# A change to a kernel

A Trainium2 kernel in raw Bass. Each change is traced through the code before it is run; then its result is given, and at the end why.

## The inputs

From the reference program:

~~~python
D_MODEL = 1024
BATCH = 1
SEQ = 256
DEPTH = 2
DEC_BATCH = 1
DEC_SEQ = 32
PAST_LEN = 128
CHUNK = 64
CONV_W = 4
EPS = 1e-6
N_AB_LAYERS = (DEPTH + 1) // 2
N_C_LAYERS = DEPTH // 2
SSD_HEADS = 16
SSD_HEAD_DIM = 64
SSD_INNER = SSD_HEADS * SSD_HEAD_DIM
SSD_GROUPS = 2
SSD_STATE = 128
SSD_CONV_DIM = SSD_INNER + 2 * SSD_GROUPS * SSD_STATE
GDN_K_HEADS = 4
GDN_V_HEADS = 8
GDN_K_DIM = 128
GDN_V_DIM = 128
GDN_CONV_DIM = 2 * GDN_K_HEADS * GDN_K_DIM + GDN_V_HEADS * GDN_V_DIM
AB_IN_DIM = SSD_INNER + SSD_CONV_DIM + SSD_HEADS + GDN_CONV_DIM + GDN_V_HEADS * GDN_V_DIM + 2 * GDN_V_HEADS
AB_MIX_DIM = SSD_INNER + GDN_V_HEADS * GDN_V_DIM
HGRN_HEADS = 8
HGRN_K_DIM = 128
HGRN_V_DIM = 128
HGRN_IN_DIM = HGRN_HEADS * (2 * HGRN_K_DIM + 2 * HGRN_V_DIM)
HGRN_BLOCK = 16
MOE_GROUPS = 4
MOE_EXPERTS_PER_GROUP = 8
MOE_EXPERTS = MOE_GROUPS * MOE_EXPERTS_PER_GROUP
MOE_TOP_K = 2
MOE_D_EXPERT = 512
MOE_ROWS = 128
~~~

The reference program's inputs, by name, type and shape:

~~~text
x_prompt: float32 [1, 256, 1024]
x_sample: float32 [1, 32, 1024]
state_ssd: float32 [1, 1, 16, 64, 128]
state_ssd_conv: float32 [1, 1, 3, 1536]
state_gdn: float32 [1, 1, 8, 128, 128]
state_gdn_conv: float32 [1, 1, 3, 2048]
state_hgrn: float32 [1, 1, 8, 128, 128]
norm_mix: float32 [2, 1024]
norm_ffn: float32 [2, 1024]
norm_final: float32 [1024]
w_in_ab: float32 [1, 1024, 5664]
ssd_conv_w: float32 [1, 4, 1536]
ssd_conv_b: float32 [1, 1536]
ssd_dt_bias: float32 [1, 16]
ssd_a_log: float32 [1, 16]
ssd_d: float32 [1, 16]
ssd_norm: float32 [1, 1024]
gdn_conv_w: float32 [1, 4, 2048]
gdn_dt_bias: float32 [1, 8]
gdn_a_log: float32 [1, 8]
gdn_norm: float32 [1, 128]
w_out_ab: float32 [1, 2048, 1024]
w_in_c: float32 [1, 1024, 4096]
hgrn_lb_logits: float32 [2, 1024]
hgrn_norm: float32 [1, 128]
w_out_c: float32 [1, 1024, 1024]
moe_w_group: float32 [2, 1024, 4]
moe_w_router: float32 [2, 1024, 32]
moe_w_gate: float32 [2, 32, 1024, 512]
moe_w_up: float32 [2, 32, 1024, 512]
moe_w_down: float32 [2, 32, 512, 1024]
~~~

## The kernel

This version passes the check below. Parts that the changes do not touch are left out, as marked.

~~~python
import concourse.bass as bass
from concourse import mybir
from contextlib import ExitStack
D_MODEL = 1024
SEQ, DEC_SEQ = 256, 32
TOK = SEQ + DEC_SEQ
P = 128
KD = D_MODEL // P
TILES = 3
LEN = [P, P, DEC_SEQ]
AT = [0, P, 2 * P]
CONV_W = 4
TAPS = CONV_W - 1
XW = TOK + TAPS
AX = [0, P, SEQ + TAPS]
# ... lines 16 to 18 left out
XBC_TILES, QKV_TILES = 12, 16
CONV_TILES = XBC_TILES + QKV_TILES
GDN_HEADS = 8
Z_TILES = 16
LEVELS = [1, 2, 4, 8, 16, 32, 64]
HEADS = 8
SCAL = SSD_HEADS + GDN_HEADS
GROUP = 512
AB_GROUPS = (CONV_TILES + Z_TILES) * P // GROUP
C_GROUPS = 4 * D_MODEL // GROUP
EXPERTS, E_PER, D_EXP = 32, 8, 512
KE = D_EXP // P
SLOTS = 32
# ... lines 32 to 34 left out
EXTRA_QUADS = -(-((2 * TOK - 1) // SLOTS) // QUAD)
# ... lines 36 to 38 left out
HEAD_ROUNDS = [(0, 3), (3, 6), (6, 8)]
AT_SMALL, AT_DECAY, AT_QUERY, AT_KEY = 4, 8, 20, 24
Z_BEFORE, Z_AFTER = [2, 1, 1, 2, 1, 2], [1, 2, 2, 1, 1, 0]
SUB = 32
INNER = 5
INVERSE = [(0, 0), (0, 1), (0, 2), (1, 0), (0, 3), (0, 4), (1, 1), (0, 5), (1, 2), (2, 0), (0, 6), (1, 3), (1, 4), (2, 1),
           (1, 5), (2, 2), (1, 6), (2, 3), (2, 4)]
# ... lines 46 to 51 stand in the diff
RT_WORDS = 1440
COLS = EXPERTS + EXTRA
QCOLS = COLS // QUAD
C_ID, C_ONES, C_TRIU, C_STRIU, C_MASK = 0, P, 2 * P, 3 * P, 4 * P
C_IOTA = C_MASK + len(LEVELS) * P
C_VAL = C_IOTA + P
C_SCAN = C_VAL + TILES
C_EPS = C_SCAN + TOK
C_EPSQ = C_EPS + 1
C_END = C_EPSQ + 1
V_NORM, V_CONV, V_BIAS = 0, 4 * KD, 4 * KD + CONV_TILES * CONV_W
V_D = V_BIAS + CONV_TILES
# ... lines 64 to 67 left out
V_END = V_LB + 2 * HEADS
R_BIAS, R_ALOG, R_END = 0, SCAL, 2 * SCAL
def build(nc, ins, outs):
    F, I32, U32 = mybir.dt.float32, mybir.dt.int32, mybir.dt.uint32
    ACT, ALU, AX_X = mybir.ActivationFunctionType, mybir.AluOpType, mybir.AxisListType.X
    xn_dram = nc.dram_tensor("xn_rows", [TOK, D_MODEL], F, kind="Internal").ap()
    wg_dram = ins["wg"].rearrange("l e (p k) f -> (l e) p (k f)", p=P)
    wu_dram = ins["wu"].rearrange("l e (p k) f -> (l e) p (k f)", p=P)
    wd_dram = ins["wd"].rearrange("l e (k p) f -> (l e) p k f", p=P)
    ctx = ExitStack()
    with ctx:
# ... lines 79 to 84 left out
        uT = sb("uT", [P, KD, TOK])
# ... lines 86 to 88 left out
        wsm = sb("wsm", [P, KD, 32])
        wrt = sb("wrt", [P, 2, KD, 36])
        ss = sb("ss", [P, 5, TILES])
        rstd = sb("rstd", [P, 5, TILES])
        ps = ctx.enter_context(nc.psum_tensor("ps", [P, 8, 512], F))
        ARENA = 37900
        arena = sb("arena", [P, ARENA])
        def at(off, *dims):
            n = 1
            for d in dims:
                n *= d
            assert off + n <= ARENA, (off, dims)
            flat = arena[:, off:off + n]
            if len(dims) == 1:
                return flat
            names = ["a", "b", "c", "d"][:len(dims)]
            return flat.rearrange("p (" + " ".join(names) + ") -> p " + " ".join(names),
                                  **dict(zip(names[1:], dims[1:])))
        def bank(b, *dims, n=1):
            flat = ps[:, b:b + n, :].rearrange("p a b -> p (a b)")
            size = 1
            for d in dims:
                size *= d
            names = ["a", "b", "c"][:len(dims)]
            if len(dims) == 1:
                return flat[:, 0:size]
            return flat[:, 0:size].rearrange("p (" + " ".join(names) + ") -> p " + " ".join(names),
                                             **dict(zip(names[1:], dims[1:])))
        def inv_bank(i):
            return bank(i, 2 * 8, SUB)
        ident = con[:, C_ID:C_ID + P]
# ... lines 120 to 137 left out
        XC = take(cur, ARENA, CONV_TILES, XW)
# ... lines 139 to 151 left out
        HT = [cat[:, 8:16, :].rearrange("p a b -> p (a b)")[:, 1024 * q:1024 * (q + 1)].rearrange("p (a b) -> p a b", a=2)
# ... lines 153 to 156 left out
        GS = [take(cur, STAGE, 8, P) for _ in range(2)]
# ... lines 158 to 167 left out
        w_first = at(RING, KD, GROUP)
# ... lines 169 to 178 left out
        def in_uT_early(*dims):
# ... lines 180 to 184 left out
            assert gcur[0] <= KD * TOK
# ... lines 186 to 190 left out
        conv_st = sb("conv_st", [P, CONV_TILES, TAPS])
        conv_new = sb("conv_new", [P, 2, CONV_TILES, TAPS])
# ... lines 193 to 204 left out
        hq, hk, hg, hv, hz = [take(cur, ARENA, HEADS, TOK) for _ in range(5)]
        in_hE = cur[0]
        hE, hQ0, hK0, hA0, hVt, hKt, hEq = [take(cur, ARENA, 8, P) for _ in range(7)]
        hcat = take(cur, ARENA, HEADS, TOK)
        hD = [take(cur, ARENA, 8, P) for _ in range(2)]
        hR = [take(cur, ARENA, 8, P) for _ in range(2)]
        xn_tile = [xn[:, q, :].rearrange("p (a b) -> p a b", a=8) for q in range(TILES)]
        cvt_flat = cvt[:, :, :].rearrange("p a b -> p (a b)")
        hA = [hA0, xn_tile[0], cvt_flat[:, 0:8 * DEC_SEQ].rearrange("p (a b) -> p a b", a=8)]
# ... lines 214 to 220 stand in the diff
        bases = [RING, 2 * EXPERT, 0]
        wgb = [at(o, KD, D_EXP) for o in bases]
        wub = [at(o + KD * D_EXP, KD, D_EXP) for o in bases]
        wdb = [at(o + 2 * KD * D_EXP, KE, D_MODEL) for o in bases]
        final_w = at(0, D_MODEL)
        uT_flat = uT[:, :, :].rearrange("p a b -> p (a b)")
        ucur = [0]
        def in_uT(*dims):
# ... lines 229 to 233 left out
            assert ucur[0] <= KD * TOK
            flat = uT_flat[:, off:off + n]
            return flat if len(dims) == 1 else flat.rearrange("p (a b) -> p a b", a=dims[0])
        in_uT(TOK)
        OPm, OBm, OBg = in_uT(6, SLOTS), in_uT(6, COLS), in_uT(6, COLS)
        ucur = [0]
        tokens = in_uT(TOK)
        xT0 = in_uT(KD, P)
        hid, sg = in_uT(H2), in_uT(H2)
        hidT = in_uT(2, 2 * SLOTS)
        weight = in_uT(TOK)
        xg = xn[:, 0, :]
        xT = [xT0, xn[:, 1, :].rearrange("p (a b) -> p a b", a=KD)]
# ... lines 247 to 274 left out
        cmp = at(3 * EXPERT, EXTRA, 32)
# ... lines 276 to 288 left out
        rs1 = at(in_hE, 4, XW)
        S = {}
# ... lines 291 to 319 left out
        def _(sp):
            sp.dma_start(h[:, 0:2, :], ins["xp"].rearrange("(t p) d -> p t d", p=P)).then_inc(S["x_loaded"], 16)
            sp.dma_start(h[0:DEC_SEQ, 2, :], ins["xs"]).then_inc(S["x_loaded"], 16)
            sp.dma_start(con[:, :], ins["con"]).then_inc(S["consts_loaded"], 16)
            sp.dma_start(vec[:, :], ins["vec"]).then_inc(S["consts_loaded"], 16)
            sp.dma_start(conv_st[:, :, :], ins["conv_st"]).then_inc(S["hist_loaded"], 16)
            def load_ring(src, groups, first, evac_base, after_first):
                for g in range(groups):
                    if g == 1:
                        after_first()
                    if g >= 3:
                        sp.wait_ge(S["proj_ps"], evac_base + 4 * (g - 2))
                    n = first + g
                    sp.dma_start(ring[g % 3].rearrange("p a b -> p (a b)"), src[g]).then_inc(S[f"ring{g % 3}"], 16)
            def small_loads():
                sp.dma_start(row[:, :], ins["row"].to_broadcast([P, R_END])).then_inc(S["small_loaded"], 16)
                sp.dma_start(wsm[:, :, :], ins["wsm"]).then_inc(S["small_loaded"], 16)
                sp.dma_start(wrt[:, :, :, :], ins["wrt"]).then_inc(S["small_loaded"], 16)
            load_ring(ins["wA"], AB_GROUPS, 0, 0, small_loads)
            sp.wait_ge(S["conv_new_ready"], 2)
            sp.dma_start(s_load, ins["st_ssd"].rearrange("(c q) n -> q c n", q=P)).then_inc(S["state_in"], 16)
# ... lines 341 to 346 left out
            sp.dma_start(GS[1], ins["st_gdn"].rearrange("h k v -> k h v")).then_inc(S["state_loaded"], 16)
            def load_rows(dst, src, g, done):
                sp.dma_start(dst.rearrange("p a b -> p (a b)").rearrange("p (c d) -> p c d", c=4),
                             src[g * 4 * P:(g + 1) * 4 * P, :].rearrange("(c p) d -> p c d", p=P)).then_inc(done, 16)
# ... lines 351 to 357 left out
            load_rows(w_first, ins["w_out_ab"], 0, S["out_loaded0"])
            store_state(0, "gdn_p")
            sp.wait_ge(S["gdn_o"], TILES)
            load_rows(ring[1], ins["w_out_ab"], 1, S["out_loaded1"])
            load_rows(ring[2], ins["w_out_ab"], 2, S["out_loaded2"])
            store_state(1, "gdn_s")
            sp.wait_ge(S["states_out"], 16 * 6)
            load_rows(ring[0], ins["w_out_ab"], 3, S["out_loaded0"])
            def load_expert(s, e, free, signals, names=("wg", "wu", "wd")):
                for buf, w, name, done in ((wgb, wg_dram, "wg", "gu_ps"), (wub, wu_dram, "wu", "gu_ps"),
# ... lines 368 to 372 left out
                    if name == "wd":
                        src, dst = w[bass.ds(e, 1)].rearrange("a p k f -> p (a k) f"), buf[s]
                    else:
                        src, dst = w[bass.ds(e, 1)].rearrange("a p f -> p (a f)"), buf[s].rearrange("p a b -> p (a b)")
                    sp.dma_start(dst, src).then_inc(signals[name], 16)
            slots = [{n: S[f"{n}{s}"] for n in ("wg", "wu", "wd")} for s in range(BUFFERS)]
            def store_rows(l):
                for i in range(TILES):
                    sp.wait_ge(S["xn_ready"], (2 * l + 1) * TILES + i + 1)
                    sp.dma_start(xn_dram[AT[i]:AT[i] + LEN[i], :], xn[0:LEN[i], i, :]).then_inc(S["xn_stored"], 16)
# ... lines 383 to 408 left out
            load_expert(2, 2, None, slots[2], ("wg",))
            def first_groups():
                for g in range(3):
                    sp.dma_start(ring[g].rearrange("p a b -> p (a b)"), ins["wC"][g]).then_inc(S[f"ring{g}"], 16)
            def final_loads():
                sp.dma_start(final_w, ins["final"].to_broadcast([P, D_MODEL])).then_inc(S["final_loaded"], 16)
            moe_loads(0, first_groups)
# ... lines 416 to 423 stand in the diff
                sp.wait_ge(S["hg_upd"], 2 + n)
                sp.dma_start(outs[name].rearrange("h k v -> k h v"), hS[n]).then_inc(S["states_out"], 16)
            sp.wait_ge(S["states_out"], 16 * 8)
            load_expert(2, EXPERTS + 2, None, slots[2], ("wd",))
            sp.wait_ge(S["cat_ready"], 6)
            load_expert(0, EXPERTS, None, slots[0])
            load_expert(1, EXPERTS + 1, None, slots[1], ("wg",))
# ... lines 431 to 436 left out
            for i in range(TILES):
                sp.wait_ge(S["xn_ready"], 4 * TILES + i + 1)
                dst = outs["y_p"][AT[i]:AT[i] + P, :] if i < 2 else outs["y_s"]
                sp.dma_start(dst, xn[0:LEN[i], i, :]).then_inc(S["y_out"], 16)
            sp.wait_ge(S["y_out"], 16 * TILES)
        @block.gpsimd
        def _(pool):
# ... lines 444 to 449 left out
            pool.wait_ge(S["conv_act"], CONV_TILES)
            pool.wait_ge(S["consts_loaded"], 32)
            for r in range(P // SUB):
# ... lines 453 to 455 left out
                p(G.tensor_copy(cid[q], ident[q, q]))
# ... lines 457 to 461 left out
            def gdn_masked(i):
# ... lines 463 to 467 left out
                elif i == 2:
# ... lines 469 to 522 left out
            for l in range(2):
# ... lines 524 to 528 left out
                def gather(c, done):
                    nc.gpsimd.indirect_dma_start(
                        out=xg, out_offset=None, in_=xn_dram,
                        in_offset=bass.IndirectOffsetOnAxis(ap=gidx[:, c:c + 1], axis=0),
                        bounds_check=TOK - 1, oob_is_err=False).then_inc(done, 16)
# ... lines 534 to 547 left out
                if l == 0:
                    for i in range(TILES):
                        L, c0 = LEN[i], AT[i]
                        pool.wait_ge(S["hg_ex"], i + 1)
                        nc.gpsimd.tensor_tensor(hK[i][:, :, 0:L], hk[:, :, c0:c0 + L], hEq[:, :, 0:L], ALU.mult)
                        nc.gpsimd.tensor_tensor(hQ[i][:, :, 0:L], hq[:, :, c0:c0 + L], hE[:, :, 0:L], ALU.mult
                                                ).then_inc(S["hg_in"], 1)
        @block.scalar
        def _(act):
# ... lines 557 to 583 left out
            for t in range(CONV_TILES):
                b = t % 4
                act.wait_ge(S["proj_ps"], t + 1)
                nc.scalar.activation(xpad[:, t, TAPS:TAPS + SEQ], ps[:, b, 0:SEQ], ACT.Copy)
                nc.scalar.activation(xpad[:, t, SEQ + 2 * TAPS:XP], ps[:, b, SEQ:TOK], ACT.Copy
                                     ).then_inc(S["proj_evac"], 1)
# ... lines 590 to 616 left out
            def z_evac(n):
                for t in range(z_next[0], z_next[0] + n):
                    act.wait_ge(S["proj_ps"], t + 1)
                    nc.scalar.activation(Z[:, t - CONV_TILES, :], ps[:, 6 + t % 2, 0:TOK], ACT.Copy
                                         ).then_inc(S["proj_evac"], 1)
                z_next[0] += n
            def ssd_exps(u):
                L = LEN[u // 2]
                GB = bank(0, 8, P, n=2)
# ... lines 626 to 631 left out
                nc.scalar.activation(dec2[u % 2], GB[:, :, L - 1], ACT.Exp).then_inc(S["ssd_exp"], 1)
# ... lines 633 to 642 left out
            def gates(g):
                act.wait_ge(S["proj_evac"], CONV_TILES + Z_TILES)
                nc.scalar.activation(Z[:, 8 * g:8 * g + 8, :], Z[:, 8 * g:8 * g + 8, :], ACT.Silu).then_inc(S["z_act"], 1)
            def gdn_setup(i):
                L = LEN[i]
                GB = bank(3, 8, P, n=2)
# ... lines 649 to 658 left out
            def gdn_values(i):
# ... lines 660 to 663 left out
                nc.scalar.activation(gVB[s][0:L], bank(3, 8, P, n=2)[0:L], ACT.Copy).then_inc(S["gdn_vb"], 1)
# ... lines 665 to 708 left out
            inv_root(rs0[:, 0:2, 0:TOK], ps[:, 0:2, 0:TOK], 1.0 / 512, eps, "rs_done")
# ... lines 710 to 712 left out
            def head_roots(l, src, rs):
                act.wait_ge(S["yg_ready"], 2 + l)
                for h0, h1 in HEAD_ROUNDS:
                    nc.scalar.activation(uT[:, h0:h1, :], src[:, h0:h1, :], ACT.Square).then_inc(S["sq2_done"], 1)
                for r, (h0, h1) in enumerate(HEAD_ROUNDS):
                    act.wait_ge(S["nrm_ps"], 4 + 3 * l + r)
                    act.wait_ge(S["nrm_done"], 3 + 3 * l + r)
                    inv_root(rs[:, 0:h1 - h0, 0:TOK], ps[:, 5:5 + h1 - h0, 0:TOK], 1.0 / P, eps, "rs_done")
            act.wait_ge(S["gdn_out"], TILES)
            head_roots(0, cat[:, 8:16, :], rs0)
            def moe_act(l):
# ... lines 724 to 729 left out
                def work(N, q, n, placed):
# ... lines 731 to 736 left out
                    nc.scalar.activation(hidT, bank(4, 2, 2 * SLOTS), ACT.Copy).then_inc(N["hidT_ready"], 1)
# ... lines 738 to 740 left out
                    for g in range(QUAD):
                        y_ = nc.scalar.activation(yb[SLOTS * q:SLOTS * (q + 1), 256 * g:256 * (g + 1)],
                                                  ps[SLOTS * g:SLOTS * (g + 1), 5, 0:256], ACT.Copy)
# ... lines 744 to 756 left out
            base = CONV_TILES + Z_TILES
            def hg_exps(i, n):
                L, c0, k = LEN[i], AT[i], hg_level(i, n)
                act.wait_ge(S["hg_d"], k + 1)
                nc.scalar.activation(hD[k % 2][:, :, 0:L], hD[k % 2][:, :, 0:L], ACT.Exp).then_inc(S["hg_e"], 1)
                if n == 1:
                    act.wait_ge(S["hg_x"], i + 1)
# ... lines 764 to 779 stand in the diff
                act.wait_ge(S["proj_ps"], base + t + 1)
# ... lines 781 to 803 stand in the diff
            squares(4)
        @block.vector
        def _(dve):
            nv = [0]
            def v(ins_):
                nv[0] += 1
                ins_.then_inc(S["dve_step"], 1)
                dve.wait_ge(S["dve_step"], nv[0])
            V = nc.vector
            def tt(out, a, b, op):
                return V.tensor_tensor(out, a, b, op)
            def bc(ap, *dims):
                return ap.to_broadcast([ap.shape[0], *dims])
            def norm(n):
# ... lines 818 to 829 left out
                for i in range(TILES):
                    for c in range(2):
                        k = 2 * i + c
                        w = vec[:, V_NORM + KD * n + 4 * c:V_NORM + KD * n + 4 * c + 4]
                        dve.wait_ge(S["xnT_ps"], 6 * n + k + 1)
                        tt(uT[:, 4 * c:4 * c + 4, AT[i]:AT[i] + LEN[i]], bank(4 + k % 4, 4, P)[:, :, 0:LEN[i]],
                           bc(w.unsqueeze(2), 4, LEN[i]), ALU.mult).then_inc(S["uT_ready"], 1)
# ... lines 837 to 848 left out
            def steps():
# ... lines 850 to 853 left out
                v(tt(s24, s24, bc(row[:, R_BIAS:R_BIAS + SCAL].unsqueeze(1), TILES, SCAL), ALU.add))
# ... lines 855 to 869 left out
                V.scalar_tensor_tensor(G24[:, :, :], dtg[:, :, :], -1.0, bc(eA[:, :].unsqueeze(1), TILES, SCAL),
# ... lines 871 to 884 left out
            for t in range(CONV_TILES):
                wv = lambda j: vec[:, V_CONV + t * CONV_W + j:V_CONV + t * CONV_W + j + 1]
                out = cvt[:, t % 2, :]
                dve.wait_ge(S["proj_evac"], t + 1)
# ... lines 889 to 907 left out
            def ssd_before(u):
                i, g = u // 2, u % 2
                L, x0, c0 = LEN[i], AX[i], AT[i]
                GB = bank(0, 8, P, n=2)
# ... lines 912 to 925 left out
                tt(tail[0:L], GB[0:L, :, L - 1], cm, ALU.subtract).then_inc(S["ssd_diff"], 1)
# ... lines 927 to 929 left out
                tt(Xtl[0:L], Xdt[0:L], bc(tail[0:L].unsqueeze(2), 8, 64), ALU.mult).then_inc(S["ssd_w"], 1)
            def ssd_after(u):
                i, g = u // 2, u % 2
                L, x0, c0 = LEN[i], AX[i], AT[i]
                st, dec = HT[1 if i == 2 else 0], dec2[u % 2]
# ... lines 935 to 939 left out
                if i == 0:
                    V.tensor_copy(st[:, g, :], bank(4, 512)).then_inc(S["ssd_upd"], 1)
                else:
                    s8 = st[:, g, :].rearrange("p (a b) -> p a b", a=8)
                    v(tt(s8, s8, bc(dec.unsqueeze(2), 8, 64), ALU.mult))
                    tt(st[:, g, :], st[:, g, :], bank(4, 512), ALU.add).then_inc(S["ssd_upd"], 1)
            dve.wait_ge(S["conv_out"], CONV_TILES)
# ... lines 947 to 974 left out
            def gdn_decay(i):
                L = LEN[i]
                GB = bank(3, 8, P, n=2)
# ... lines 978 to 982 left out
                tt(gTail[i][0:L], GB[0:L, :, L - 1], cm, ALU.subtract).then_inc(S["gdn_diff"], 1)
            def gdn_mats(i):
# ... lines 985 to 988 left out
                tt(pair(gDKK[i][0:L])[:, :, :, 0:L], pair(gDm[0:L])[:, :, :, 0:L],
                   bc(bank(5, 4, P)[0:L, :, 0:L].unsqueeze(2), 4, 2, L), ALU.mult).then_inc(S["gdn_mats"], 1)
# ... lines 991 to 999 left out
                tt(gB[i][0:L, 0], gDc[i][0:L], bc(cmask[0:L, 0].unsqueeze(1), 8, SUB), ALU.mult).then_inc(S["gdn_b0"], 1)
            def gdn_scores(i):
                L = LEN[i]
                tt(pair(gDQK[i][0:L])[:, :, :, 0:L], pair(gDm[0:L])[:, :, :, 0:L],
                   bc(bank(6, 4, P)[0:L, :, 0:L].unsqueeze(2), 4, 2, L), ALU.mult).then_inc(S["gdn_dqk"], 1)
# ... lines 1005 to 1039 left out
            def gdn_state(i):
                st, s = GS[1 if i == 2 else 0], i % 2
                dve.wait_ge(S["gdn_o"], i + 1)
                if i == 0:
                    V.tensor_copy(st, bank(5, 8, P, n=2)).then_inc(S["gdn_upd"], 1)
                else:
                    v(tt(st, st, bc(gDec[i].unsqueeze(2), 8, P), ALU.mult))
                    tt(st, st, bank(5, 8, P, n=2), ALU.add).then_inc(S["gdn_upd"], 1)
# ... lines 1048 to 1087 left out
            def head_norm(l, x, z, rs, w):
# ... lines 1089 to 1091 left out
                for r, (h0, h1) in enumerate(HEAD_ROUNDS):
                    xr = x[:, h0:h1, :]
                    dve.wait_ge(S["rs_done"], 4 + 3 * l + r)
                    tt(xr, xr, rs[:, 0:h1 - h0, 0:TOK], ALU.mult).then_inc(S["nrm_done"], 1)
# ... lines 1096 to 1102 left out
            def turned(n, i):
                for c in range(2):
# ... lines 1105 to 1107 left out
                    tt(uT[:, 4 * c:4 * c + 4, AT[i]:AT[i] + LEN[i]], bank(5 + k % 3, 4, P)[:, :, 0:LEN[i]],
                       bc(w.unsqueeze(2), 4, LEN[i]), ALU.mult).then_inc(S["uT_ready"], 1)
            def residual(l):
# ... lines 1111 to 1115 left out
                for j in range(4):
                    t_ = tt(h[0:DEC_SEQ, 2, 256 * j:256 * j + 256], h[0:DEC_SEQ, 2, 256 * j:256 * j + 256],
                            ps[32 * j:32 * j + 32, 4, 0:256], ALU.add)
                t_.then_inc(S["h_ready"], 1)
# ... lines 1120 to 1208 left out
            def moe_dve(l):
# ... lines 1210 to 1212 left out
                nw = vec[:, V_NORM + KD * (2 * l + 1):V_NORM + KD * (2 * l + 2)]
                for r in range(TILES):
                    v(V.tensor_scalar(tokens[:, AT[r]:AT[r] + LEN[r]], iota[:, 0:LEN[r]], float(AT[r]), None, ALU.add))
# ... lines 1216 to 1218 left out
                def xT_evac(N, n, buf):
                    dve.wait_ge(N["xg_T"], n + 1)
                    tt(buf, bank(0, KD, P, n=2), bc(nw.unsqueeze(2), KD, P), ALU.mult).then_inc(N["xT_ready"], 1)
# ... lines 1222 to 1267 left out
            tt(lbv[:, 1:3, :], lg, bc(lbv[:, 0:1, :], 2, HEADS), ALU.subtract).then_inc(S["decay_in"], 1)
            dve.wait_ge(S["decay_act"], 1)
            v(tt(lbv[:, 3, :], lbv[:, 1, :], lbv[:, 2, :], ALU.add))
            v(V.reciprocal(lbv[:, 3, :], lbv[:, 3, :]))
            v(tt(lbv[:, 1:3, :], lbv[:, 1:3, :], bc(lbv[:, 3:4, :], 2, HEADS), ALU.mult))
            v(tt(lbv[:, 4, :], lbv[:, 1, :], lbv[:, 2, :], ALU.add))
            v(tt(lbv[:, 4, :], lbv[:, 4, :], lbv[:, 1, :], ALU.subtract))
            v(V.tensor_scalar(lbv[:, 5, :], lbv[:, 4, :], -1.0, 1.0, ALU.mult, ALU.add))
            dve.wait_ge(S["proj_evac"], CONV_TILES + Z_TILES + HEADS)
# ... lines 1277 to 1282 stand in the diff
                                       ALU.mult, ALU.add))
            for i in range(TILES):
                L, c0 = LEN[i], AT[i]
                v(V.memset(hA[i], 0.0))
                if i == 0:
                    dve.wait_ge(S["proj_evac"], CONV_TILES + Z_TILES + 2 * HEADS)
                lv = [n for n, b in enumerate(LEVELS) if b < L]
# ... lines 1290 to 1292 left out
                def to_middle(n):
                    b, k = LEVELS[n], hg_level(i, n)
                    (glo, ghi), (lo, hi) = halves(hg[:, :, c0:c0 + L], b), halves(hD[k % 2][:, :, 0:L], b)
                    mid = bc(glo[:, :, :, b - 1:b], 8, L // (2 * b), b)
# ... lines 1297 to 1299 left out
                def scaled(n):
                    b, k = LEVELS[n], hg_level(i, n)
                    dve.wait_ge(S["hg_e"], k + 1)
                    (klo, _), (_, qhi) = halves(hk[:, :, c0:c0 + L], b), halves(hq[:, :, c0:c0 + L], b)
# ... lines 1304 to 1306 left out
                def keep(n):
                    m = hg_level(i, n) + i
                    msk = ident if n == 0 else mask(n - 1)
                    dve.wait_ge(S["hg_att"], m + 1)
                    need(dve, S["hg_keep"], m)
                    V.copy_predicated(hA[i][0:L, :, 0:L], bc(msk[0:L, 0:L].bitcast(U32).unsqueeze(1), 8, L),
                                      bank(step_bank(m), 8, P, n=2)[0:L, :, 0:L]).then_inc(S["hg_keep"], 1)
                to_middle(0)
                for n in range(len(lv)):
                    if n + 1 < len(lv):
                        to_middle(n + 1)
                    if n == 0:
                        need(dve, S["hg_in"], i)
                        tt(hEq[:, :, 0:L], bc(hg[:, :, c0 + L - 1:c0 + L], 8, L), hg[:, :, c0:c0 + L], ALU.subtract
                           ).then_inc(S["hg_x"], 1)
# ... lines 1322 to 1337 stand in the diff
            residual(1)
            moe_dve(1)
            norm(4)
        @block.tensor
        def _(pe):
            MM = nc.tensor.matmul
            def norm(n):
                for i in range(TILES):
                    pe.wait_ge(S["xn_ready"], n * TILES + i + 1)
                    L = LEN[i]
                    for c in range(2):
# ... lines 1349 to 1351 left out
                        for j in range(4):
                            t_ = nc.tensor.transpose(bank(4 + k % 4, 4, P)[:, j, 0:L],
                                                     xn[0:L, i, 4 * c + j::KD], ident[0:L, 0:L])
                        t_.then_inc(S["xnT_ps"], 1)
            def project(tiles, first, group, between, start=0, banks=(0, 1, 2, 3)):
                for t in range(start, tiles):
                    s = (t // 4) % 3
                    if t % 4 == 0:
                        pe.wait_ge(S[f"ring{s}"], 16 * (ring_use(group, t // 4)))
                    if t >= 4:
                        pe.wait_ge(S["proj_evac"], first + t + 1 - len(banks))
                    for k in range(KD):
                        m_ = MM(ps[:, banks[t % len(banks)], 0:TOK], ring[s][:, k, (t % 4) * P:(t % 4 + 1) * P], uT[:, k, :],
                                start=(k == 0), stop=(k == KD - 1))
                    m_.then_inc(S["proj_ps"], 1)
                    between(t)
            def small_steps(t):
                if t == AT_SMALL:
                    pe.wait_ge(S["small_loaded"], 48)
                    for i in range(TILES):
                        for k in range(KD):
                            m_ = MM(ps[0:LEN[i], 4 + i, 0:32], uT[:, k, AT[i]:AT[i] + LEN[i]], wsm[:, k, :],
                                    start=(k == 0), stop=(k == KD - 1))
                        m_.then_inc(S["small_ps"], 1)
                elif t == AT_DECAY:
# ... lines 1377 to 1381 left out
                elif t == AT_QUERY:
                    pe.wait_ge(S["cum_ready"], 1)
                    channel_sums(1)
                elif t == AT_KEY:
# ... lines 1386 to 1401 left out
            project(CONV_TILES, 0, 0, small_steps)
            z_next = [CONV_TILES]
            def project_z(n):
                project(z_next[0] + n, 0, 0, lambda t: None, z_next[0], (6, 7))
                z_next[0] += n
            def ssd_states_in():
# ... lines 1408 to 1410 left out
                for c in range(2):
                    for j in range(4):
                        t_ = nc.tensor.transpose(bank(c, 4, P)[:, j, :], s_load[:, 4 * c + j, :], ident)
                    t_.then_inc(S["st_T"], 1)
            pe.wait_ge(S["proj_evac"], CONV_TILES)
# ... lines 1416 to 1432 left out
            for u in range(2 * TILES):
                i, g = u // 2, u % 2
                L = LEN[i]
                st = HT[1 if i == 2 else 0]
# ... lines 1437 to 1455 left out
            pe.wait_ge(S["proj_evac"], CONV_TILES + Z_TILES)
            def ssd_turn(n):
                need(pe, S["ssd_final"], n)
                for c in range(2):
                    for j in range(4):
                        t_ = nc.tensor.transpose(bank(c, 4, P)[:, j, :], HT[n][:, c, P * j:P * j + P], ident)
                    t_.then_inc(S["st_T"], 1)
# ... lines 1463 to 1475 left out
            def gdn_keys(i):
# ... lines 1477 to 1480 left out
                for j in range(4):
# ... lines 1482 to 1484 left out
                    t_ = nc.tensor.transpose(bank(7, 4, P)[0:L, j, :], kk, ident)
                t_.then_inc(S["gdn_in"], 1)
            def gdn_values(i):
# ... lines 1488 to 1492 left out
                for hd in range(8):
                    t_ = nc.tensor.transpose(bank(3, 8, P, n=2)[0:L, hd, :], XC[:, 20 + hd, x0:x0 + L], ident)
                t_.then_inc(S["gdn_vt"], 1)
# ... lines 1496 to 1545 left out
            def gdn_known(i):
                L, x0, st = LEN[i], AX[i], GS[1 if i == 2 else 0]
                if i == 2:
                    pe.wait_ge(S["state_loaded"], 16)
# ... lines 1550 to 1570 left out
            def gdn_output(i):
                L, s, st = LEN[i], i % 2, GS[1 if i == 2 else 0]
# ... lines 1573 to 1673 left out
            def turn_tile(n, i):
                pe.wait_ge(S["h_ready"], (n - 1) * TILES + i + 1)
                L = LEN[i]
                for c in range(2):
# ... lines 1678 to 1680 left out
                    for j in range(4):
                        t_ = nc.tensor.transpose(bank(5 + k % 3, 4, P)[:, j, 0:L],
                                                 h[0:L, i, 4 * c + j::KD], ident[0:L, 0:L])
                    t_.then_inc(S["xnT_ps"], 1)
# ... lines 1685 to 1727 left out
            def moe_pe(l):
# ... lines 1729 to 1745 left out
                def turn(N):
                    for k in range(KD):
                        t_ = nc.tensor.transpose(bank(0, KD, P, n=2)[:, k, :], xg[:, k::KD], ident)
                    t_.then_inc(N["xg_T"], 1)
# ... lines 1750 to 1757 left out
                def turn_hidden(N, n):
                    pe.wait_ge(N["hid_ready"], n + 1)
                    need(pe, N["hidT_ready"], n)
                    for m in range(2):
                        t_ = nc.tensor.transpose(bank(4, 2, 2 * SLOTS)[:, m, :], hid[2 * SLOTS:, m * P:(m + 1) * P],
                                                 ident[2 * SLOTS:, 2 * SLOTS:])
                    t_.then_inc(N["hT_ps"], 1)
                def down(N, s, n):
# ... lines 1766 to 1768 left out
                    for k in range(KE):
                        src, m = k // 2, k % 2
# ... lines 1771 to 1837 left out
            def hg_step(i, n):
                L, c0 = LEN[i], AT[i]
                m = hg_level(i, n) + i
                if n == 0 and i == 0:
                    pe.wait_ge(S["decay_in"], 2)
                    pe.wait_ge(S["proj_evac"], CONV_TILES + Z_TILES + 2 * HEADS)
                if m >= 2:
                    pe.wait_ge(S["hg_keep"], m - 1)
                if n:
                    pe.wait_ge(S["hg_qk"], hg_level(i, n))
                for hd in range(8):
                    R = hR[(hg_level(i, n) - 1) % 2][:, hd, 0:L]
# ... lines 1850 to 1891 stand in the diff
def step_bank(m):
    return 4 + 2 * (m % 2)
def inv_step(i, n):
    return INVERSE.index((i, n))
def inv_product(i, n):
    return PRODUCTS.index((i, n))
def hg_level(i, n):
    return sum(sum(b < LEN[j] for b in LEVELS) for j in range(i)) + n
def ring_use(projection, group):
    slot = group % 3
    before = len(range(slot, AB_GROUPS, 3)) if projection else 0
# ... lines 1903 to 1905 left out
    before = len(range(slot, 4, 3)) if first else 0
    return before + group // 3 + 1
def constants():
# ... lines 1909 to 1918 left out
    for t in range(TILES):
        c[:, C_VAL + t] = AT[t] + np.arange(P) + 1
    c[:, C_SCAN:C_SCAN + TOK] = 1
    for t in range(TILES):
        c[:, C_SCAN + AT[t]] = 0
# ... lines 1924 to 1926 left out
def lay_out(x):
# ... lines 1928 to 1932 left out
    tile = lambda m: np.ascontiguousarray(
        m.reshape(P, KD, -1, GROUP).transpose(2, 0, 1, 3)).reshape(-1, P, KD * GROUP)
    part = np.split(f["w_in_c"][0], 4, axis=1)
    chan = lambda m: m.reshape(-1, P).T
    conv_w = np.concatenate([f["ssd_conv_w"][0], f["gdn_conv_w"][0]], axis=1).reshape(CONV_W, CONV_TILES, P)
    conv_b = np.concatenate([f["ssd_conv_b"][0], np.zeros(QKV_TILES * P, np.float32)])
    vec = np.concatenate(
        [f[n][l].reshape(P, KD) for l in range(2) for n in ("norm_mix", "norm_ffn")]
        + [conv_w.transpose(2, 1, 0).reshape(P, -1), chan(conv_b), chan(np.repeat(f["ssd_d"][0], 64)),
           chan(f["ssd_norm"][0]), f["gdn_norm"][0][:, None], f["hgrn_norm"][0][:, None],
           f["hgrn_lb_logits"].reshape(2, HEADS, P).transpose(2, 0, 1).reshape(P, -1)], axis=1)
    st = np.concatenate([f["state_ssd_conv"][0, 0], f["state_gdn_conv"][0, 0]], axis=1)
    return {
# ... lines 1946 to 1948 left out
        "wsm": np.ascontiguousarray(np.concatenate([dt, a, b], axis=1).reshape(P, KD, 32)),
        "wrt": np.ascontiguousarray(np.concatenate([f["moe_w_group"], f["moe_w_router"]], axis=2)
                                    .reshape(2, P, KD, 36).transpose(1, 0, 2, 3)),
        "wA": tile(main), "wC": tile(np.concatenate([part[1], part[0], part[2], part[3]], axis=1)),
# ... lines 1953 to 1955 left out
        "conv_st": np.ascontiguousarray(st.reshape(TAPS, CONV_TILES, P).transpose(2, 1, 0)),
        "st_ssd": f["state_ssd"].reshape(SSD_HEADS * 64, 128), "st_gdn": f["state_gdn"][0, 0],
        "st_hgrn": f["state_hgrn"][0, 0],
    }
OUTS = {"y_p": (SEQ, D_MODEL), "y_s": (DEC_SEQ, D_MODEL), "conv": (2, P, CONV_TILES, TAPS),
        "ssd_p": (SSD_HEADS * 64, P), "ssd_s": (SSD_HEADS * 64, P), "gdn_p": (8, P, P), "gdn_s": (8, P, P),
        "hgrn_p": (8, P, P), "hgrn_s": (8, P, P)}
def kernel(**inputs):
# ... lines 1964 to 1968 left out
    ins = {n: nc.dram_tensor(f"in_{n}", a.shape, _mybir.dt.from_np(a.dtype), kind="ExternalInput").ap()
           for n, a in arrays.items()}
    outs = {n: nc.dram_tensor(f"out_{n}", s, _mybir.dt.float32, kind="ExternalOutput").ap() for n, s in OUTS.items()}
# ... lines 1972 to 1975 left out
    cut = XBC_TILES * P
    ssd = lambda a: a.reshape(1, 1, SSD_HEADS, 64, P)
    hd = lambda a: a.reshape(1, 1, 8, P, P)
# ... lines 1979 to 1981 left out
~~~

## The check

Each version is built for the chip and then run in the instruction-level simulator with its race detector on. The run must end, and the outputs must be finite and agree with the reference within bounds. A version can fail by a data race, a semaphore race, a deadlock, NaN or inf, wrong values, a read of memory that it has not written, or a refusal by the build. The simulator fills memory that was never written with NaN and refuses most reads of bytes that still belong to an earlier tile.

## Change 1, to the kernel above

~~~diff
--- before.py
+++ after.py
@@ -46,6 +46,8 @@
 PRODUCTS = [step for step in INVERSE if step[1]]
 AT_FORGET = HEADS + 3
 HG_STEPS = [(i, n) for i in range(TILES) for n in range(1 + sum(b < LEN[i] for b in LEVELS))]
+HG_TILE = 3 * HEADS
+HG_KEPT = [sum(1 for step in HG_STEPS if step[0] <= i) for i in range(TILES)]
 STEP_AT = [2 * HEADS + j * (2 * HEADS - 1) // (len(HG_STEPS) - 1) for j in range(len(HG_STEPS))]
 LAST_BANKS = [6, 2, 0]
 NOWHERE = 1.0e6
@@ -214,7 +216,7 @@
         hQ = [hQ0, xn_tile[1], take(cur, ARENA, 8, DEC_SEQ)]
         hK = [hK0, xn_tile[2], take(cur, ARENA, 8, DEC_SEQ)]
         hDec = [cvt_flat[:, 8 * (DEC_SEQ + q):8 * (DEC_SEQ + q + 1)] for q in range(TILES)]
-        tok_rows = [(hKt, hVt), (hE, hEq)]
+        tok_rows = [(hKt, hVt), (at(2 * KD * GROUP + 2048, 8, P), at(2 * KD * GROUP + 3072, 8, P))]
         hS = [at(2 * KD * GROUP, 8, P), at(2 * KD * GROUP + 1024, 8, P)]
         lbv = sb("lbv", [P, 6, HEADS])
         EXPERT = 3 * KD * D_EXP
@@ -416,8 +418,9 @@
             for g in range(3, C_GROUPS):
                 sp.wait_ge(S["proj_ps"], (AB_GROUPS + g - 2) * 4)
                 sp.dma_start(ring[g % 3].rearrange("p a b -> p (a b)"), ins["wC"][g]).then_inc(S[f"ring{g % 3}"], 16)
+            sp.wait_ge(S["proj_ps"], (AB_GROUPS + 6) * 4)
+            sp.dma_start(hS[1], ins["st_hgrn"].rearrange("h k v -> k h v")).then_inc(S["state_loaded"], 16)
             sp.wait_ge(S["proj_ps"], (AB_GROUPS + C_GROUPS) * 4)
-            sp.dma_start(hS[1], ins["st_hgrn"].rearrange("h k v -> k h v")).then_inc(S["state_loaded"], 16)
             for g in range(2):
                 load_rows(ring[g], ins["w_out_c"], g, S[f"out_loaded{g}"])
             for n, name in enumerate(("hgrn_p", "hgrn_s")):
@@ -764,16 +767,18 @@
                     nc.scalar.activation(hE[:, :, 0:L], hg[:, :, c0:c0 + L], ACT.Exp)
                     nc.scalar.activation(hEq[:, :, 0:L], hEq[:, :, 0:L], ACT.Exp)
                     nc.scalar.activation(hDec[i], hg[:, :, c0 + L - 1], ACT.Exp).then_inc(S["hg_ex"], 1)
-            def hg_rows(i):
+            def hg_rows(i, part):
                 L = LEN[i]
-                kt, vt = tok_rows[i % 2]
-                act.wait_ge(S["hg_tr"], i + 1)
-                if i == 1:
-                    act.wait_ge(S["hg_in"], TILES)
-                elif i == 2:
-                    act.wait_ge(S["hg_y"], 1)
-                nc.scalar.activation(kt[0:L], bank(4, 8, P, n=2)[0:L], ACT.Copy)
-                nc.scalar.activation(vt[0:L], bank(6, 8, P, n=2)[0:L], ACT.Copy).then_inc(S["hg_acc"], 1)
+                act.wait_ge(S["hg_tr"], 2 * i + part + 1)
+                if i == 2:
+                    act.wait_ge(S["hg_y"], 2)
+                src = bank(4 + 2 * part if i == 2 else 2, 8, P, n=2)
+                nc.scalar.activation(tok_rows[i % 2][part][0:L], src[0:L], ACT.Copy).then_inc(S["hg_acc"], 1)
+            def hg_result(i):
+                L, c0 = LEN[i], AT[i]
+                act.wait_ge(S["hg_y"], 2 * i + 1)
+                src = bank(0 if i == 2 else 2, 8, P, n=2)
+                nc.scalar.activation(hcat[:, :, c0:c0 + L], src[:, :, 0:L], ACT.Copy).then_inc(S["hg_out"], 1)
             act.wait_ge(S["decay_in"], 1)
             nc.scalar.activation(lbv[:, 1:3, :], lbv[:, 1:3, :], ACT.Exp).then_inc(S["decay_act"], 1)
             for t in range(4 * HEADS):
@@ -781,23 +786,23 @@
                 part, hd = t // HEADS, t % HEADS
                 dst = (hg, hq, hv, hz)[part]
                 fn = (ACT.Sigmoid, ACT.Silu, ACT.Copy, ACT.Silu)[part]
-                nc.scalar.activation(dst[:, hd, :], ps[:, t % 4, 0:TOK], fn).then_inc(S["proj_evac"], 1)
+                b = t % 4 if t < HG_TILE else t % 2
+                nc.scalar.activation(dst[:, hd, :], ps[:, b, 0:TOK], fn).then_inc(S["proj_evac"], 1)
                 if t == AT_FORGET:
                     act.wait_ge(S["decay_in"], 2)
                     nc.scalar.activation(hg, hg, ACT.Ln).then_inc(S["decay_act"], 1)
+                if t >= HG_TILE:
+                    i, part = divmod(t - HG_TILE, 4)
+                    if part < 2:
+                        hg_rows(i, part)
+                    elif part == 2:
+                        hg_result(i)
                 for (i, n), at_tile in zip(HG_STEPS, STEP_AT[:1] + STEP_AT):
                     if at_tile == t and n < sum(b < LEN[i] for b in LEVELS):
                         hg_exps(i, n)
-            for i in range(TILES):
-                L = LEN[i]
-                c0 = AT[i]
-                if i == 0:
-                    hg_rows(0)
-                if i + 1 < TILES:
-                    hg_rows(i + 1)
-                act.wait_ge(S["hg_y"], i + 1)
-                nc.scalar.activation(hcat[:, :, c0:c0 + L], bank(2, 8, P, n=2)[:, :, 0:L], ACT.Copy
-                                     ).then_inc(S["hg_out"], 1)
+            hg_rows(2, 0)
+            hg_rows(2, 1)
+            hg_result(2)
             act.wait_ge(S["hg_out"], TILES)
             head_roots(1, hcat, rs1)
             moe_act(1)
@@ -1277,6 +1282,14 @@
             v(tt(hg, hg, bc(lbv[:, 5, :].unsqueeze(2), HEADS, TOK), ALU.mult))
             v(tt(hg, hg, bc(lbv[:, 4, :].unsqueeze(2), HEADS, TOK), ALU.add))
             V.tensor_scalar(hk, hg, -1.0, 1.0, ALU.mult, ALU.add).then_inc(S["decay_in"], 1)
+            def hg_state(i):
+                st = hS[1 if i == 2 else 0]
+                dve.wait_ge(S["hg_y"], 2 * i + 2)
+                if i == 0:
+                    V.tensor_copy(st, bank(2, 8, P, n=2)).then_inc(S["hg_upd"], 1)
+                else:
+                    v(tt(st, st, bc(hDec[i].unsqueeze(2), 8, P), ALU.mult))
+                    tt(st, st, bank(2, 8, P, n=2), ALU.add).then_inc(S["hg_upd"], 1)
             dve.wait_ge(S["decay_act"], 2)
             for hd in range(HEADS):
                 v(V.tensor_tensor_scan(hg[:, hd, :], con[:, C_SCAN:C_SCAN + TOK], hg[:, hd, :], 0.0,
@@ -1322,16 +1335,10 @@
                     scaled(n)
                     keep(n)
                 keep(len(lv))
-            for i in range(TILES):
-                st = hS[1 if i == 2 else 0]
-                if i == 2:
-                    dve.wait_ge(S["state_loaded"], 32)
-                dve.wait_ge(S["hg_y"], i + 1)
-                if i == 0:
-                    V.tensor_copy(st, bank(0, 8, P, n=2)).then_inc(S["hg_upd"], 1)
-                else:
-                    v(tt(st, st, bc(hDec[i].unsqueeze(2), 8, P), ALU.mult))
-                    tt(st, st, bank(0, 8, P, n=2), ALU.add).then_inc(S["hg_upd"], 1)
+                if i == 1:
+                    hg_state(0)
+            hg_state(1)
+            hg_state(2)
             dve.wait_ge(S["hg_upd"], TILES)
             dve.wait_ge(S["hg_out"], TILES)
             head_norm(1, hcat, hz, rs1, vec[:, V_HNORM:V_HNORM + 1])
@@ -1850,42 +1857,65 @@
                     a_, b_ = (R, R) if n else (hk[:, hd, c0:c0 + L], hq[:, hd, c0:c0 + L])
                     m_ = MM(bank(step_bank(m), 8, P, n=2)[0:L, hd, 0:L], a_, b_, start=True, stop=True)
                 m_.then_inc(S["hg_att"], 1)
-            def hg_turn(i):
-                L, c0 = LEN[i], AT[i]
-                pe.wait_ge(S["hg_in"], i + 1)
+            def hg_turn(i, part):
+                L, c0, b = LEN[i], AT[i], 4 + 2 * part if i == 2 else 2
+                if part == 0:
+                    pe.wait_ge(S["hg_in"], i + 1)
+                    if i == 0:
+                        pe.wait_ge(S["proj_evac"], CONV_TILES + Z_TILES + HG_TILE)
+                    elif i == 1:
+                        pe.wait_ge(S["hg_upd"], 1)
+                    else:
+                        pe.wait_ge(S["hg_keep"], len(HG_STEPS))
+                elif i < 2:
+                    pe.wait_ge(S["hg_acc"], 2 * i + 1)
                 for hd in range(8):
-                    nc.tensor.transpose(bank(4, 8, P, n=2)[0:L, hd, :], hK[i][:, hd, 0:L], ident)
-                    t_ = nc.tensor.transpose(bank(6, 8, P, n=2)[0:L, hd, :], hv[:, hd, c0:c0 + L], ident)
+                    src = hv[:, hd, c0:c0 + L] if part else hK[i][:, hd, 0:L]
+                    t_ = nc.tensor.transpose(bank(b, 8, P, n=2)[0:L, hd, :], src, ident)
                 t_.then_inc(S["hg_tr"], 1)
+            def hg_output(i):
+                L = LEN[i]
+                st, vt = hS[1 if i == 2 else 0], tok_rows[i % 2][1]
+                pe.wait_ge(S["hg_acc"], 2 * i + 2)
+                pe.wait_ge(S["hg_keep"], HG_KEPT[i])
+                if i == 1:
+                    pe.wait_ge(S["hg_upd"], 1)
+                elif i == 2:
+                    pe.wait_ge(S["state_loaded"], 32)
+                    pe.wait_ge(S["proj_evac"], CONV_TILES + Z_TILES + 4 * HEADS)
+                for hd in range(8):
+                    out = bank(0 if i == 2 else 2, 8, P, n=2)[:, hd, 0:L]
+                    m_ = MM(out, vt[0:L, hd, :], hA[i][0:L, hd, 0:L], start=True, stop=(i == 0))
+                    if i:
+                        m_ = MM(out, st[:, hd, :], hQ[i][:, hd, 0:L], start=False, stop=True)
+                m_.then_inc(S["hg_y"], 1)
+            def hg_gain(i):
+                L = LEN[i]
+                kt, vt = tok_rows[i % 2]
+                pe.wait_ge(S["hg_out"], min(i + 1, 2))
+                if i == 2:
+                    pe.wait_ge(S["hg_upd"], 2)
+                for hd in range(8):
+                    m_ = MM(bank(2, 8, P, n=2)[:, hd, :], kt[0:L, hd, :], vt[0:L, hd, :], start=True, stop=True)
+                m_.then_inc(S["hg_y"], 1)
             def steps(t):
                 for (i, n), at_tile in zip(HG_STEPS, STEP_AT):
                     if at_tile == t:
                         hg_step(i, n)
-            project(4 * HEADS, CONV_TILES + Z_TILES, 1, steps)
-            pe.wait_ge(S["proj_evac"], CONV_TILES + Z_TILES + 4 * HEADS)
-            pe.wait_ge(S["hg_keep"], len(HG_STEPS))
-            hg_turn(0)
-            for i in range(TILES):
-                L = LEN[i]
-                st = hS[1 if i == 2 else 0]
-                GB = bank(0, 8, P, n=2)
-                kt, vt = tok_rows[i % 2]
-                pe.wait_ge(S["hg_acc"], i + 1)
-                if i + 1 < TILES:
-                    hg_turn(i + 1)
-                if i:
-                    pe.wait_ge(S["hg_upd"], i)
-                    pe.wait_ge(S["hg_out"], i)
-                if i == 2:
-                    pe.wait_ge(S["state_loaded"], 32)
-                for hd in range(8):
-                    out = bank(2, 8, P, n=2)[:, hd, 0:L]
-                    MM(out, vt[0:L, hd, :], hA[i][0:L, hd, 0:L], start=True, stop=(i == 0))
-                    if i:
-                        MM(out, st[:, hd, :], hQ[i][:, hd, 0:L], start=False, stop=True)
-                for hd in range(8):
-                    m_ = MM(GB[:, hd, :], kt[0:L, hd, :], vt[0:L, hd, :], start=True, stop=True)
-                m_.then_inc(S["hg_y"], 1)
+                if t >= HG_TILE:
+                    i, part = divmod(t - HG_TILE, 4)
+                    if part < 2:
+                        hg_turn(i, part)
+                    elif part == 2:
+                        hg_output(i)
+                    else:
+                        hg_gain(i)
+            project(HG_TILE, CONV_TILES + Z_TILES, 1, steps)
+            project(4 * HEADS, CONV_TILES + Z_TILES, 1, steps, HG_TILE, (0, 1))
+            hg_turn(2, 0)
+            hg_turn(2, 1)
+            hg_output(2)
+            hg_gain(2)
             round_sums(1, 0)
             project_out(hcat, 2, 4, out_steps_1)
             moe_pe(1)
~~~

### Trace

1. Hunks in order.
 - Constants: `HG_TILE` = 24, and `HG_KEPT` = 8, 16, 22 (the steps number 8, 8, 6).
 - `tok_rows[1]` moves from `(hE, hEq)` to arena words 10240..11264 and 11264..12288.
 - SP: the `hS[1]` load moves to after `proj_ps` 68.
 - ACT: `hg_rows` splits in two parts, `hg_result` is new, C tiles from 24 use banks `t % 2`, and both run inside the tile loop.
 - DVE: `hg_state` replaces the tail loop and is called once inside the step loop.
 - PE: `hg_turn(i, part)`, `hg_output` and `hg_gain` run from `steps`, and the projection is split with banks (0, 1) from tile 24. `hg_tr`, `hg_acc` and `hg_y` now count to 6.

2. Do words 8192..12288 hold something live?
 - `hS` starts at `2 * KD * GROUP` = 8192. The printed `take` calls for hq to hR come to 11520 + 7168 + 2304 + 2048 + 2048 = 25088 words, plus 512 for `hQ[2]` and `hK[2]`, so 25600. With a start of 12288 that is 37888 against `ARENA` 37900, so these buffers plausibly begin after a ring of three 4096-word slots. The ring definition is left out.
 - On that layout the new rows and both states lie in ring slot 2. C groups 0..7 use slots 0,1,2,0,1,2,0,1, so slot 2's last reader is group 5, tiles 20..23.
 - `AB_GROUPS` is 11, so the moved load waits for (11+6)*4 = 68 = 44+24, which is tile 23 complete. That equals the last reader exactly.
 - ACT first writes `tok_rows[1]` at tile 28, after `proj_ps` 73. DVE first writes `hS[0]` after `hg_y` 2, which PE raises after tile 27. Both are later than the last read.

3. Who overwrites those words next?
 - `load_expert(2, EXPERTS + 2, ..., ("wd",))` covers 8192..12288. It follows `states_out` 128, which needs `hg_upd` 3, which needs `hg_y` 6.
 - The readers of `tok_rows[1]` are `hg_output(1)` and `hg_gain(1)`, counts 3 and 4. They finish earlier.

4. Projection banks.
 - Tile 24 writes bank 0 and waits for `first + 24 + 1 - 2` = base+23. Bank 0's last tile was 20, evacuated by base+21.
 - Tile 25 writes bank 1 with base+24. Tile 26 reuses bank 0 with base+25, which covers tile 24. Tile 31 waits base+30, covering 29. ACT reads `t % 2`, which matches `banks[t % 2]`.
 - Banks 2 and 3 last held tiles 22 and 23. `hg_turn(0, 0)` waits base+24, which also completes `hv` (tiles 16..23).

5. Banks 2 and 3, one hand-over at a time.
 - K turn 0; ACT copy, `hg_acc` 1; V turn waits `hg_acc` 1; copy gives 2; `hg_output(0)` waits 2, giving `hg_y` 1; `hg_result(0)` waits 1, giving `hg_out` 1; `hg_gain(0)` waits `hg_out` 1, giving `hg_y` 2; `hg_state(0)` gives `hg_upd` 1; `hg_turn(1, 0)` waits it.
 - Tile 1 repeats with `hg_acc` 3 and 4, `hg_y` 3 and 4, `hg_out` 2, `hg_upd` 2.
 - For tile 2 the turns use banks 4..7 after `hg_keep` 22, so every `copy_predicated` reader of those banks has finished. `hg_output(2)` uses banks 0 and 1 after base+32, and `hg_gain(2)` uses 2 and 3 after `hg_upd` 2. Each bank passes between engines only through a completion count.

6. Does moving these waits into the loop make a cycle? `STEP_AT` runs 16,16,17,18,18,19,20,21 | 21,22,23,23,24,25,26,26 | 27,28,28,29,30,31. ACT uses the list shifted by one.
 - t=24: PE does step (1,4), needing `hg_qk` 11, whose exponent (1,3) ACT ran at 23. Then it turns K. ACT's `hg_rows(0,0)` is met, then exps (1,5).
 - t=25: PE step (1,5) uses exps (1,4) from ACT 23. The V turn needs `hg_acc` 1 from ACT 24.
 - t=26: steps (1,6) and (1,7) use exps from ACT 24 and 25. `hg_output(0)` needs `hg_acc` 2 from ACT 25 and `hg_keep` 8.

7. The dangerous place is `if i == 1: hg_state(0)`, since DVE stops there before `to_middle(0)` of tile 2, while ACT at t=26 runs `hg_exps(2, 0)`, which waits for that very `hg_d` 15.
 - DVE needs `hg_y` 2, from `hg_gain(0)` at PE t=27. Can PE reach it with ACT stopped?
 - PE tile 27 needs base+26. ACT has already evacuated tile 26, giving base+27.
 - Step (2,0) has m = 16, needs `hg_keep` 15 and, with n = 0, no `hg_qk`. DVE's tile 1 gives 16 keeps before stopping.
 - `hg_gain(0)` needs `hg_out` 1, and `hg_result(0)` stands before `hg_exps(2, 0)` in ACT's t=26.
 - So PE raises `hg_y` to 2, DVE goes on, and ACT is released. No cycle.

8. The remaining trips.
 - t=28: tile 28 needs base+27, present. Step (2,1) uses exps (2,0); (2,2) uses exps (2,1) from ACT 27. The K turn of tile 1 needs `hg_upd` 1, raised by the DVE call just followed.
 - t=29: step (2,3) uses exps (2,2), which ACT runs at 28 after `hg_rows(1,0)`, whose turn PE issued at 28.
 - t=30: step (2,4) uses exps (2,3) from ACT 28; `hg_output(1)` needs `hg_acc` 4 from ACT 29 and `hg_keep` 16.
 - t=31: step (2,5) uses exps (2,4) from ACT 29; `hg_gain(1)` needs `hg_out` 2 from ACT 30.
 - After the loop: `hg_turn(2, ·)` needs `hg_keep` 22, which DVE reaches before `hg_state(1)`. That in turn waits `hg_y` 4, already issued.

9. Removed waits.
 - DVE's `state_loaded` 32 is gone from the state update. `hg_state(2)` waits `hg_y` 6, and PE passed `state_loaded` 32 in `hg_output(2)` before those matmuls. The order carries through PE.
 - ACT's `hg_in` 3 guarded `hE` and `hEq` as row buffers, which they no longer are. `rs1` still lies on `hE`; it is written after `hg_out` 3, reached through PE's `hg_in` 3.
 - `tok_rows[0]` is rewritten for tile 2 after `hg_y` 2, past both of its readers.

10. State and accumulation.
 - `hg_output(1)` reads `hS[0]` after `hg_upd` 1; `hg_state(1)` overwrites it after `hg_y` 4. `hgrn_p` is stored at `hg_upd` 2.
 - `hDec[i]` is written before `hg_ex`, then Pool, `hg_in`, PE and `hg_y` lead to DVE.
 - The Trainium skill's PSUM page warns that a second group's opening matmul clears the first group's bits in the bank. Here each head's second matmul directly follows its first, so no group is open when the next starts.

11. After the block, bank 0 is read by ACT and bank 2 by DVE, the reverse of before. DVE waits both `hg_upd` 3 and `hg_out` 3 before `head_norm`. `head_roots` waits `yg_ready`, and its sums use banks 5..7, already evacuated by `hg_acc` 6. The waits inside `project_out` are left out.

12. Weighing: no fault was followed to failure. The riskiest new access is the `hS[1]` load and the row copies into ring slot 2 during the projection, closed by `sp.wait_ge(S["proj_ps"], (AB_GROUPS + 6) * 4)` and by tile 28 coming later. The nearest thing to a deadlock is step 7, closed by `hg_result` standing before `hg_exps`. The forecast is a pass, with the left-out ring and output-projection lines as the remaining doubt.

Verdict before the run: it passes the check (chance of passing: 87 in 100).

### Result

The version passed the check. It also gave the right result on a Trainium2 chip.

## Why change 1 passed

A near version deadlocked:

~~~text
DeadlockException: Deadlock detected!
simulate(): machine quiescent with 53 timeline(s) still parked — deadlock:
  core 0 I-11475: parked on SemWait { wait: SyncWait { sync_type: semaphore, id: 189, ant_name: Some("hg_out"), wait_mode: sem_ge_imm, wait_value: Some(1), wait_reg: None }, receive_overhead_ns: 29 }
  core 0 I-1447: parked on SemWait { wait: SyncWait { sync_type: semaphore, id: 186, ant_name: Some("hg_ex"), wait_mode: sem_ge_imm, wait_value: Some(3), wait_reg: None }, receive_overhead_ns: 35 }
[cut]
~~~

From that version to this one:

~~~diff
--- before.py
+++ after.py
@@ -792,7 +792,4 @@
                     act.wait_ge(S["decay_in"], 2)
                     nc.scalar.activation(hg, hg, ACT.Ln).then_inc(S["decay_act"], 1)
-                for (i, n), at_tile in zip(HG_STEPS, STEP_AT[:1] + STEP_AT):
-                    if at_tile == t and n < sum(b < LEN[i] for b in LEVELS):
-                        hg_exps(i, n)
                 if t >= HG_TILE:
                     i, part = divmod(t - HG_TILE, 4)
@@ -801,4 +798,7 @@
                     elif part == 2:
                         hg_result(i)
+                for (i, n), at_tile in zip(HG_STEPS, STEP_AT[:1] + STEP_AT):
+                    if at_tile == t and n < sum(b < LEN[i] for b in LEVELS):
+                        hg_exps(i, n)
             hg_rows(2, 0)
             hg_rows(2, 1)
~~~

The place that could most easily have broken is a ring of waits at tile 26. DVE stops in `hg_state(0)`, placed by `if i == 1:` before tile 2's `to_middle(0)`, until `hg_y` reaches 2. That count comes from PE's `hg_gain(0)` at tile 27, which waits `hg_out` 1. ACT raises it in `hg_result(0)` at its own tile 26. In the same trip ACT runs `hg_exps(2, 0)`, waiting `hg_d` 15, which DVE can give only after `hg_state(0)` (likely in `to_middle`; that increment is left out).

ACT issues in program order, so the order inside its trip decides. Here the `hg_result(i)` branch stands before the `hg_exps` loop: `hg_out` reaches 1, PE goes on, DVE resumes, ACT's wait is met.

The near version differs only in having that loop first. Its message shows a wait on `hg_out` 1, which in the code is `hg_gain(0)`'s `min(i + 1, 2)`, and one on `hg_ex` 3, which is Pool's wait for tile 2 and follows from ACT never reaching `hg_exps(2, 1)`. The ACT and DVE waits are not in the printed part, so their places in the ring are likely, read from the code. The rule comes from the code, and the message bears it out.

The trace in hindsight. The forecast was right. Step 7 decided it: it found the ring that closes in the near version, and named `hg_result` standing before `hg_exps` as what opens it, which is exactly the line order the near version lacks. Recounted: `hg_level(2, 0)` is 14, so `hg_d` 15; `m` is 16, so `hg_keep` 15 against 16 given; tile 27 waits base+26. Step 2's layout assumed three 4096-word slots from word 0, and step 11 left the waits in `project_out` open; both rested on left-out lines. The simulator pass with its race detector, and the right result on a chip, leave no fault seen there, though the chip run shows only that run's timing.

To carry over. When work of one stage is moved into another stage's loop on several in-order engines, follow each new wait round the engines, and check that within a trip the increment another engine needs is issued before the wait which that engine's progress must meet.
